# A change to a kernel

A Trainium2 kernel in raw Bass. Each change is traced through the code before it is run; then its result is given, and at the end why.

## The inputs

From the reference program:

~~~python
D_MODEL = 1024
BATCH = 1
SEQ = 256
DEPTH = 2
DEC_BATCH = 8
DEC_SEQ = 8
PAST_LEN = 2048
PAGE_SIZE = 128
HEAD_DIM = 128
DN_HEADS = 4
MOBA_HEADS = 4
DN_WIDTH = DN_HEADS * HEAD_DIM
MOBA_WIDTH = MOBA_HEADS * HEAD_DIM
MIX_WIDTH = DN_WIDTH + MOBA_WIDTH
DN_CONV = 4
DN_CHUNK = 64
MOBA_BLOCK = 256
MOBA_TOPK = 3
MOBA_QCHUNK = 32
SC_CONV = 3
FFN_CONV = 3
D_FF = 2816
N_ATT_LAYERS = (DEPTH + 1) // 2
N_CONV_LAYERS = DEPTH // 2
OFF_DN_QKV = 0
OFF_DN_Z = 3 * DN_WIDTH
OFF_DN_BETA = OFF_DN_Z + DN_WIDTH
OFF_DN_A = OFF_DN_BETA + DN_HEADS
OFF_MB_QKV = OFF_DN_A + DN_HEADS
IN_MIX_WIDTH = OFF_MB_QKV + 3 * MOBA_WIDTH
DEEPNORM_ALPHA = (2.0 * DEPTH) ** 0.25
DEEPNORM_BETA = (8.0 * DEPTH) ** -0.25
LN_EPS = 1e-5
NORM_EPS = 1e-6
NEG_INF = -1e30
kernel_name = "hybrid_gdn_moba_shortconv_step"
~~~

The reference program's inputs, by name, type and shape:

~~~text
x_prompt: float32 [1, 256, 1024]
x_sample: float32 [8, 8, 1024]
cache_k: float32 [1, 160, 128, 4, 128]
cache_v: float32 [1, 160, 128, 4, 128]
state_dn: float32 [1, 8, 4, 128, 128]
state_dn_conv: float32 [1, 8, 3, 1536]
state_sc_conv: float32 [1, 8, 2, 1024]
state_ffn_conv: float32 [2, 8, 2, 2816]
page_table: int32 [8, 16]
w_in_mix: float32 [1, 1024, 3592]
dn_conv_w: float32 [1, 4, 1536]
dn_a_log: float32 [1, 4]
dn_dt_bias: float32 [1, 4]
dn_norm_w: float32 [1, 128]
w_out_mix: float32 [1, 1024, 1024]
w_in_sc: float32 [1, 1024, 3072]
sc_conv_w: float32 [1, 3, 1024]
w_out_sc: float32 [1, 1024, 1024]
ln_mix_g: float32 [2, 1024]
ln_mix_b: float32 [2, 1024]
w_up: float32 [2, 1024, 5632]
ffn_conv_w: float32 [2, 3, 2816]
w_down: float32 [2, 2816, 1024]
ln_ffn_g: float32 [2, 1024]
ln_ffn_b: float32 [2, 1024]
~~~

## The kernel

This version passes the check below. Parts that the changes do not touch are left out, as marked.

~~~python
from contextlib import ExitStack
import concourse.bass as bass
from concourse import mybir
F32 = mybir.dt.float32
F32R = mybir.dt.float32r
I32 = mybir.dt.int32
ALU = mybir.AluOpType
ACT = mybir.ActivationFunctionType
AX = mybir.AxisListType
P = 128
D = 1024
KD = D // P
SEQ, NB, NT = 256, 8, 8
SMP = NB * NT
TOK = SEQ + SMP
H, HD = 4, 128
# ... lines 17 to 44 left out
PA_DN, PA_SC, PA_LMG, PA_LMB, PA_NW, PA_N = 0, 48, 72, 88, 104, 105
# ... lines 46 to 51 left out
v_hi v_lo v_mm o_row o_mm o_hi o_lo
# ... lines 53 to 59 left out
    def up(self, ins, name):
        self.made.append(name)
        assert self.names[len(self.made) - 1] == name, (name, len(self.made))
        ins.then_inc(self.sem, 1)
    def wait(self, eng, name):
        eng.wait_ge(self.sem, self.value[name])
# ... lines 66 to 70 left out
invu16 vn0 vn2 o0 st0 o2 ks1 stS0 vn1 stS1 o1 st1 stS2 stS3 oss0 oss1 oss2 oss3 kvT0 kvT1 kvT2 ps0 ps1 kvT3 kvT4 kvT5
pT0 pT1 pT2 po0 po1 f0_hist mean0 stat0 f0_tail0 f0_tail1 f0_tail2 f0_tail3 f0_tail4 f0_tail5 mean1 stat1
sc_hist sc_tail0 sc_tail1 f1_hist mean2 stat2 f1_tail0 f1_tail1 f1_tail2 f1_tail3 f1_tail4 f1_tail5 mean3 stat3 yT0
yT1 yT2 yT3 yT4 yT5
""".split(),
    "act": """
# ... lines 77 to 84 stand in the diff
msq3 lnv3 rstd3 ln3_0 ln3_1 ln3_2 ln3_3 ln3_4 ln3_5 ln3_6 ln3_7 y1 y3 y5
""".split(),
    "dve": """
gz xl0 xres0 xl1 xres1 xl2 xres2 xl3 xres3 xl4 xres4 xl5 xres5 xl6 xl7 xres6 xres7 ba gxa gx gone beta gsp g ug2
# ... lines 89 to 95 stand in the diff
r2_0 r2_1 r2_2 r2_3 r2_4 r2_5 r2_6 r2_7 mean2 vara2 var2 centred2
t2_2_0 t2_2_1 t2_2_2 xl2_0 t2_2_3 xl2_1 t2_2_4 xl2_2 t2_2_5 t2_2_6 xl2_4 t2_2_7 xl2_5 xl2_7 r3_0 r3_1 r3_2 r3_3 r3_4 r3_5 r3_6 r3_7 mean3 vara3 var3 centred3
t2_3_0 t2_3_1 t2_3_2 t2_3_3 t2_3_4 t2_3_5 t2_3_6 t2_3_7 y0 y2 y4
""".split(),
    "pool": """
# ... lines 101 to 115 left out
def trunk_program(nc, a, o):
    ctx = ExitStack()
    with ctx:
# ... lines 119 to 121 left out
        bank = [ctx.enter_context(nc.psum_tensor(f"bank{i}", [P, 512], F32)) for i in range(8)]
        raw = sb("raw", [P, 2 * KD * 512])
        hi = sb("hi", [P, 2, KD, 256], F32R)
        lo = sb("lo", [P, 2, KD, 256], F32R)
        xh = sb("xh", [P, KD, TOK], F32R)
        xl = sb("xl", [P, KD, TOK], F32R)
        xres = sb("xres", [P, KD, TOK])
        par = sb("par", [P, 3, P])
        ident = sb("ident", [P, P])
# ... lines 131 to 154 left out
        zsb = sb("zsb", [P, H, TOK], stack=s1)
# ... lines 156 to 178 left out
        qg = sb("qg", [P, H, TOK], stack=s2)
# ... lines 180 to 186 left out
        vring = sb("vring", [P, 4, 2, 512], stack=s3)
# ... lines 188 to 205 left out
        voh = sb("voh", [SMP, 512], F32R, stack=s3)
        vol = sb("vol", [SMP, 512], F32R, stack=s3)
# ... lines 208 to 225 left out
        PE, AC, DV, PO = step["pe"], step["act"], step["dve"], step["pool"]
# ... lines 227 to 257 left out
        oT = qk3[:, 0:4, 0:TOK]
# ... lines 259 to 264 left out
        def vec(pack, row):
            return par[:, pack, row:row + 1]
        par2 = par[:, :, :].rearrange("p a c -> p (a c)")
        l2n = sc0[:, 0:8 * LD].rearrange("p (c w) -> p c w", w=LD)
# ... lines 269 to 281 stand in the diff
        ALL, VALL = NB * UNITS, NB * VUNITS
        VALUES = {8: (1, 0), 10: (1, 1), 12: (1, 2), 14: (1, 3), 0: (2, 4), 2: (2, 5), 4: (2, 6), 5: (2, 7)}
        ROUND_V = {3: (1, 0), 5: (1, 1), 8: (1, 2), 10: (1, 3), 12: (1, 4), 14: (1, 5), 0: (2, 6), 2: (2, 7)}
        LAST_V = VALL - VUNITS
# ... lines 286 to 312 left out
        def _(sp_):
# ... lines 314 to 317 left out
            def slot_free(n):
                sp_.wait_ge(s["lo_done"], 2 * (n - 1))
                sp_.wait_ge(s["raw_in"], 32 * n)
            def load_whole(n, src, nk=KD):
                sp_.dma_start(weight(n)[:, 0:nk, :], src).then_inc(s["raw_in"], 32)
            sp_.dma_start(ptab[:, :], a["page_table"].rearrange("(a b) n -> a (b n)", a=1)).then_inc(s["pt_in"], 16)
            for landed, x in (("xleft_in", slice(0, 512)), ("xtok_in", slice(512, D))):
                sp_.dma_start(xtok[:, 0:2, x], a["x_prompt"][0].rearrange("(t p) d -> p t d", p=P)[:, :, x])\
                    .then_inc(s[landed], 16)
                sp_.dma_start(xtok[0:SMP, 2, x], a["x_sample"].rearrange("b t d -> (b t) d")[:, x]).then_inc(s[landed], 16)
            sp_.dma_start(weight(0)[:, :, 0:256], w_mix[:, :, 0:256]).then_inc(s["first_in"], 16)
            sp_.dma_start(weight(0)[:, :, 256:512], w_mix[:, :, 256:512]).then_inc(s["raw_in"], 32)
            for n in range(1, SLOT_MIX):
                if n == 1:
                    sp_.wait_ge(s["raw_in"], 32)
                if n > 1:
                    slot_free(n)
                c0 = 512 * n if n < 4 else 2056 + 512 * (n - 4)
                load_whole(n, w_mix[:, :, c0:c0 + 512])
            slot_free(S_OUT)
            load_whole(S_OUT, w_out[:, :, 0:512])
            sp_.wait_ge(s["pt_in"], 16)
            listed = {}
            def load_list(n):
                _, x = nc.values_load_multi_w_load_instructions(ptab[0:1, 4 * n:4 * n + 4], engines=[sp_.engine], min_val=0,
# ... lines 343 to 345 left out
            def load_pair(out, cache, landed, n):
                for u in range(2):
                    x = listed[2 * n + u]
                    sp_.dma_start(out[:, u, :], cache[bass.ds(x, 1)].rearrange("o p h d -> (o p) (h d)")).then_inc(s[landed], 16)
            for n in range(4 * NB + V_LAG // 2):
                if n < 4 * NB:
                    load_list(n)
                if n == 0:
                    PE.wait(sp_, "o1")
                    DV.wait(sp_, "qg1")
                if n == 1:
                    PE.wait(sp_, "stS2")
                if n == 2:
                    sp_.wait_ge(s["stores"], 16 * 7)
                if n < 4 * NB:
                    after(sp_, "kT_mm", 4 * (n - KS) + 4)
# ... lines 362 to 368 stand in the diff
                        after(sp_, "v_lo", m - VS + 1)
                        load_pair(vpages[m % VS], a["cache_v"][0], f"v_in{m % VS}", m)
# ... lines 371 to 377 stand in the diff
                w_up = a["w_up"][layer].rearrange("(k p) c -> p k c", p=P)
                w_dn = a["w_down"][layer].rearrange("(k p) c -> p k c", p=P)
                with sp_.Fori(0, SLOT_FFN) as i:
                    slot_free(i + S_UP[layer])
                    w = weight(i + S_UP[layer])
                    sp_.dma_start(w[:, :, 0:256], w_up[:, :, bass.ds(i * 256, 256)]).then_inc(s["raw_in"], 16)
                    sp_.dma_start(w[:, :, 256:512], w_up[:, :, bass.ds(i * 256 + DFF, 256)]).then_inc(s["raw_in"], 16)
                with sp_.Fori(0, 2) as i:
# ... lines 386 to 391 left out
            with sp_.Fori(0, 4) as i:
                slot_free(i + S_SC)
                w = weight(i + S_SC)
                sp_.dma_start(w[:, :, 0:256], w_sc[:, :, bass.ds(i * 256 + D, 256)]).then_inc(s["raw_in"], 16)
                sp_.dma_start(w[:, :, 256:512], w_sc[:, :, bass.ds(i * 256 + 2 * D, 256)]).then_inc(s["raw_in"], 16)
            with sp_.Fori(0, 2) as i:
                slot_free(i + (S_SC + 4))
                load_whole(i + (S_SC + 4), w_sc[:, :, bass.ds(i * 512, 512)])
            with sp_.Fori(0, SLOT_OUT) as i:
# ... lines 401 to 403 left out
            for i in range(6):
                half, tile = divmod(i, 3)
                x = slice(512 * half, 512 * half + 512)
                (AC if i % 2 else DV).wait(sp_, f"y{i}")
                y = o["y_p"][0, P * tile:P * tile + P, x] if tile < 2 else o["y_s"].rearrange("b t d -> (b t) d")[:, x]
                sp_.dma_start(y, hraw_y(tile)[:, x]).then_inc(s["y_out"], 16)
            sp_.wait_ge(s["y_out"], 16 * 6)
        @block.gpsimd
        def _(pool):
# ... lines 413 to 420 left out
            link(pool.memset(ident[:], 0.0))
            select(ident[:], [[-1, P]], 0, 1, 1.0, ALU.not_equal)
            PO.up(pool.memset(ones[:], 1.0), "ident_done")
            PAR = [(a["dn_conv_w"].rearrange("l k (c p) -> (l k c) p", p=P), 0, PA_DN, 48),
# ... lines 425 to 427 left out
                   (a["dn_norm_w"], 0, PA_NW, 1),
# ... lines 429 to 520 left out
            def queries_lo(b):
                pool.wait_ge(s["q_hi"], b + 1)
                pool.tensor_tensor(query_rows(b, 96), query_fp(b), query_rows(b, 32), ALU.subtract).then_inc(s["q_lo"], 1)
            DV.wait(pool, "rowc")
# ... lines 525 to 531 left out
            for n in range(LAST_V):
                pool.wait_ge(s["v_hi"], n + 1)
                pool.tensor_tensor(vls[n % 3], vpages[n % VS], vhs[n % 3], ALU.subtract).then_inc(s["v_lo"], 1)
# ... lines 535 to 557 left out
            def normed_lo(n, pack, row):
# ... lines 559 to 566 left out
                for m in range(KD):
                    if m not in POOL_X:
                        DV.wait(pool, f"xl{n}_{m}")
# ... lines 570 to 612 left out
        def _(act):
            def copy(out, in_):
                return act.activation(out, in_, ACT.Copy)
            def split_hi(n, p, landed="raw_in", count=32):
                act.wait_ge(s[landed], 32 * n + count)
                act.wait_ge(s["chunk_done"], 4 * n + (2 * p - 2 + CREDIT))
                copy(hi[:, p], weight(n)[:, :, 256 * p:256 * p + 256]).then_inc(s["hi_done"], 1)
# ... lines 620 to 652 left out
            mix_slot(3, lambda j: act.activation(zsb[:, j, :], bank[j][:, 0:TOK], ACT.Silu).then_inc(s["rel_act"], 1))
# ... lines 654 to 661 left out
            def to_heads(i):
                return lambda j: copy(mbh[:, 4 * i + j, :], bank[j][:, 0:TOK]).then_inc(s["rel_act"], 1)
# ... lines 664 to 695 left out
            for place_, t in enumerate(ORDER):
# ... lines 697 to 700 left out
                AC.up(act.activation(gate(EGC, t, n), gate(GC, t, n), ACT.Exp), f"egc{t}")
                act.activation(gate(KD_, t, n), gate(KD_, t, n), ACT.Exp)
                if t < 2:
                    act.activation(gate(EGL, t), gate(GL, t), ACT.Exp)
                else:
                    act.activation(eglS[:, :], small[:, 8:40], ACT.Exp)
# ... lines 707 to 709 left out
                if t:
                    AC.up(act.activation(t4(vnew[:, 0:H * n]), gcb[:, 0:H * n].rearrange("p (h c) -> p h c", h=H),
                                         ACT.Exp), f"egcb{t}")
                act.activation(dsc[0][0:n, 0:H * n], dsc[0][0:n, 0:H * n], ACT.Exp)
                AC.up(act.activation(dsc[1][0:n, 0:H * n], dsc[1][0:n, 0:H * n], ACT.Exp, scale=-1.0), f"decay{t}")
# ... lines 715 to 718 left out
                if t == LAST:
                    PE.wait(act, "ksT")
                    for u in range(2):
                        ins = copy(kq[:, 256 * u:256 * u + 256].rearrange("p (a t) -> p a t", t=NT),
                                   bank[7][:, :].rearrange("p (a u t) -> p a u t", u=2, t=NT)[:, :, u, :])
                    AC.up(ins, "ksTsb")
            for n, (l, t) in enumerate(INV):
                sz = TILES[t][1]
                if l == 0:
                    continue
                PE.wait(act, f"invw{n}")
                AC.up(copy(wsb[t][0:sz, 0:H * sz], bank[(0, 3, 6)[t]][0:sz, 0:H * sz]), f"wsb{n}")
            PE.wait(act, "vn0")
            AC.up(copy(vnew[:, :], bank[0][:, :]), "vnsb0")
            PE.wait(act, "vn2")
            AC.up(copy(vnewS, bank[7][0:SMP, :]), "vnsb2")
            PE.wait(act, "o0")
            AC.up(copy(oT[:, :, 0:128], t4(bank[1][:, :])), "oT0")
            PE.wait(act, "st0")
            PE.wait(act, "vn1")
            AC.up(copy(vnew[:, :], bank[0][:, :]), "vnsb1")
            PE.wait(act, "o1")
            AC.up(copy(oT[:, :, 128:256], t4(bank[1][:, :])), "oT1")
            for h in range(H):
                DV.wait(act, "oT2")
                AC.wait(act, "oT1")
                AC.up(act.activation(qg[:, h, :], oT[:, h, :], ACT.Square), f"osq{h}")
            def o_logs(hs):
                for h in hs:
                    PE.wait(act, f"oss{h}")
                    AC.up(act.activation(qg[:, h, :], bank[6 + h % 2][:, 0:TOK], ACT.Ln, scale=1.0 / HD, bias=eps6[:, 0:1]),
                          f"oln{h}")
            def kv_rows(cs):
                for i in cs:
                    n = TILES[i % 3][1]
# ... lines 754 to 783 stand in the diff
                    AC.wait(act, "kvtok5")
                    AC.up(copy(voh[:, :], kvtok[0:SMP, 1, 2, :]), "voh")
            def kT_hi(n):
                act.wait_ge(s["kT_mm"], n + 1)
                after(act, "s_mm", n - 2)
                copy(kTh[:, n % 3, :], bank[n % 3][:, :]).then_inc(s["kT_hi"], 1)
            def queries(b):
                act.wait_ge(s["q_fp"], b + 1)
                copy(query_rows(b, 32), query_fp(b)).then_inc(s["q_hi"], 1)
            def v_hi(n):
# ... lines 794 to 797 left out
                copy(vhs[n % 3], vpages[n % VS]).then_inc(s["v_hi"], 1)
            def exponentials(c):
                act.wait_ge(s["shifted"], c + 1)
                after(act, "pT_mm", c)
                act.activation(prob[0:32, 512:576], sbias[0:32, c % 2, 512:576], ACT.Exp, bias=shift[0:32, 2:3],
                               accum_out=dn[0:32, 2:3])
                for i in range(2):
                    x = slice(BLK * i, BLK * i + BLK)
                    ins = act.activation(prob[:, x], sbias[:, c % 2, x], ACT.Exp, bias=shift[:, i:i + 1],
                                         accum_out=dn[:, i:i + 1])
                ins.then_inc(s["p_exp"], 1)
            def turned(c):
                act.wait_ge(s["pT_mm"], c + 1)
                after(act, "v_mm", VUNITS * c)
                copy(pTs[:, 0:NPG, 0, :], bank[6][:, :].rearrange("p (j r) -> p j r", r=32))
                copy(pTs[0:SMP, NPG, 0, :], pTown_b).then_inc(s["pT_hi"], 1)
            def out_rows(d):
# ... lines 815 to 817 left out
                act.activation(orow[:, :], bank[5][0:SMP, :], ACT.Identity, scale=rinv[:, 2 * (d % 2) + 1:2 * (d % 2) + 2])\
                   .then_inc(s["o_row"], 1)
            def out_hi(d):
                act.wait_ge(s["o_mm"], d + 1)
                copy(xh[:, 4:8, SEQ + NT * d:SEQ + NT * d + NT], bank[6][:, 0:32].rearrange("p (h t) -> p h t", h=H))\
                    .then_inc(s["o_hi"], 1)
            o_logs((0, 1))
            queries(0)
            queries(1)
            kT_hi(0)
            kT_hi(1)
            for b in range(NB + 2):
# ... lines 830 to 837 stand in the diff
                        out_rows(b - 2)
                    if u == 7 and 1 <= b <= NB:
                        turned(b - 1)
                    if u in ROUND_V and 0 <= b - ROUND_V[u][0] < NB:
# ... lines 842 to 846 left out
            act.wait_ge(s["v_mm"], VALL)
# ... lines 848 to 853 left out
            def norm(n, gpack, grow, bpack, brow, following):
# ... lines 855 to 860 left out
                AC.up(act.activation(lnt[:, 3, :], lnt[:, 3, :], ACT.Exp, scale=-0.5), f"rstd{n}")
                for m in range(KD):
# ... lines 863 to 865 left out
                    out, name = (xh, f"lnh{n}_{m}") if n < 3 else (xres, f"ln{n}_{m}")
                    AC.up(act.activation(out[:, m, :], xres[:, m, :], ACT.Identity, bias=vec(bpack, brow + m)), name)
            cb3 = cb[:, :].rearrange("p (c w) -> p c w", w=WF)
            def history(name, n):
                PE.wait(act, f"{name}_hist")
                PO.wait(act, f"{name}_zero")
                AC.up(copy(cb3[:, 0:n, 258:338].rearrange("p c (b s) -> p c b s", s=10)[:, :, :, 0:2],
                           bank[6][:, 0:16 * n].rearrange("p (c b k) -> p c b k", c=n, b=NB)), f"{name}_hist")
            def tails(name, n, groups):
                for g in groups:
                    w = min(512, P * n - 512 * g)
                    PE.wait(act, f"{name}_tail{g}")
                    AC.up(copy(rows[0:18, 512 * g:512 * g + w], bank[TAIL_BANK[g % 3]][0:18, 0:w]), f"{name}_tail{g}")
            def feed_forward(layer):
                base = S_UP[layer]
                act.preload_act_table(ACT.Gelu)
                with act.Fori(0, SLOT_FFN) as i:
                    for j in (0, 1):
                        chunk(i + base, j)
                        copy(cb[:, bass.ds((2 * i + j) * WF + 2, SEQ)], bank[j][:, 0:SEQ])
                        copy(cb[:, bass.ds((2 * i + j) * WF + 258, 80)].rearrange("p (b s) -> p b s", s=10)[:, :, 2:10],
# ... lines 887 to 892 left out
                    for j in (0, 1):
                        act.wait_ge(s["h_done"], 2 * i + (KF * layer + j + 3))
                        copy(hh[:, bass.ds(2 * i + j, 1), :], hraw[:, j:j + 1, :]).then_inc(s["hh_done"], 1)
# ... lines 896 to 929 left out
            with act.Fori(0, 4) as i:
                n = i + S_SC
                for j in (0, 1):
                    chunk(n, j)
                    act.wait_ge(s["sc_prod"], 2 * i + (j + 1))
                    copy(hraw[:, j, :], bank[j][:, 0:TOK]).then_inc(s["rel_act"], 1)
# ... lines 936 to 955 left out
        def _(dve):
# ... lines 957 to 962 left out
            def tt(out, a_, b_, op):
                return dve.tensor_tensor(out, a_, b_, op)
# ... lines 965 to 969 left out
            for k in range(KD):
                if k == 6:
                    split_lo(0, 0)
                AC.wait(dve, f"xh{k}")
# ... lines 974 to 1051 left out
            for place_, t in enumerate(ORDER):
# ... lines 1053 to 1082 left out
                if t == 1:
                    AC.wait(dve, "egcb1")
                    DV.up(tt(qg[:, :, 128:256], qk3[:, 0:4, 128:256], t4(vnew[:, :]), ALU.mult), "qg1")
# ... lines 1086 to 1093 left out
            for n, (l, t) in enumerate(INV):
                sz = TILES[t][1]
                w, u, v = ((0, 1, 2), (3, 4, 5), (6, 7, 7))[t]
                if l == 0:
                    PE.wait(dve, f"invw{n}")
                    PO.wait(dve, f"lm{n}")
                    tt(t4(TT[t]), mid(ident[0:sz, 0:sz], H), t4(bank[w][0:sz, 0:H * sz]), ALU.subtract)
                    DV.up(tt(t4(T_[t]), mid(ident[0:sz, 0:sz], H), t4(lmb[n % 2][0:sz, 0:H * sz]), ALU.subtract), f"inv{n}")
                else:
                    PE.wait(dve, f"invu{n}")
                    off = 256 if t == 2 else 0
                    if l < (6, 6, 2)[t]:
                        tt(T_[t], T_[t], bank[u][0:sz, 0:H * sz], ALU.subtract)
                    DV.up(tt(TT[t], TT[t], bank[v][0:sz, off:off + H * sz], ALU.subtract), f"inv{n}")
# ... lines 1108 to 1139 left out
            DV.up(tt(oT[:, :, SEQ:TOK].rearrange("p h (b t) -> p h b t", t=NT),
# ... lines 1141 to 1151 left out
            def prompt(u):
                if u == 0:
                    DV.wait(dve, "spread")
                    DV.wait(dve, "oT2")
# ... lines 1156 to 1196 stand in the diff
                                 xh[:, 4:8, 128 * t:128 * t + 128], ALU.subtract), f"pol{t}")
                    AC.wait(dve, "voh")
                    DV.up(tt(vol[:, :], kvtok[0:SMP, 1, 2, :], voh[:, :], ALU.subtract), "vol")
            dve.memset(qp[:, :, :].bitcast(F32), 0.0)
            DV.up(dve.memset(qpf[:, :, :], 0.0), "rowc0")
            dve.memset(dn[:, :], 0.0)
            for i in range(2):
                tt(fold[:, 32 * i:32 * i + 32], ident[:, 0:32], ident[:, 32:64], ALU.add)
            DV.up(tt(prob[:, 0:32], ident[:, 64:96], ident[:, 96:128], ALU.add), "foldb")
            DV.wait(dve, "foldb")
            for i in range(2):
                ins = tt(fold[:, 32 * i:32 * i + 32], fold[:, 32 * i:32 * i + 32], prob[:, 0:32], ALU.add)
            DV.up(ins, "rowc")
            DV.wait(dve, "rowc")
# ... lines 1211 to 1215 left out
            def kT_lo(n):
                dve.wait_ge(s["kT_hi"], n + 1)
                tt(kTl[:, n % 3, :], bank[n % 3][:, :], kTh[:, n % 3, :], ALU.subtract).then_inc(s["kT_lo"], 1)
            def bias(b, pr):
                dve.wait_ge(s["s_mm"], b * UNITS + (8 * pr + 8))
                after(dve, "p_exp", b - 1)
                q = slice(64 * pr, 64 * pr + 64)
                dve.scalar_tensor_tensor(out=sbias[q, b % 2, 0:512], in0=bank[3 + pr][0:64, :], scalar=SCALE,
                                         in1=keyb[q, :], op0=ALU.mult, op1=ALU.add).then_inc(s["bias_hi"], 1)
            def bias_lo(b, pr):
# ... lines 1226 to 1228 left out
                q = slice(64 * pr, 64 * pr + 64)
# ... lines 1230 to 1260 left out
            def shifts(c):
# ... lines 1262 to 1267 left out
                for g in range(4):
                    tt(shift[32 * g:32 * g + 32, 0:2], pen_b[:, 2 * g:2 * g + 2], r1[:, 0:1].to_broadcast([32, 2]), ALU.subtract)
                dve.tensor_scalar(shift[0:32, 2:3], r1[:, 0:1], -1.0, None, ALU.mult).then_inc(s["shifted"], 1)
            def turned(c):
                dve.wait_ge(s["pT_hi"], c + 1)
                tt(pTs[:, 0:NPG, 1, :], bank[6][:, :].rearrange("p (j r) -> p j r", r=32), pTs[:, 0:NPG, 0, :], ALU.subtract)
                tt(pTs[0:SMP, NPG, 1, :], pTown_b, pTs[0:SMP, NPG, 0, :], ALU.subtract).then_inc(s["pT_lo"], 1)
# ... lines 1275 to 1279 left out
            def out_lo(d):
                dve.wait_ge(s["o_hi"], d + 1)
                x = slice(SEQ + NT * d, SEQ + NT * d + NT)
                tt(xl[:, 4:8, x], bank[6][:, 0:32].rearrange("p (h t) -> p h t", h=H), xh[:, 4:8, x], ALU.subtract)\
                    .then_inc(s["o_lo"], 1)
            def v_lo(n):
                dve.wait_ge(s["v_hi"], n + 1)
                tt(vls[n % 3], vpages[n % VS], vhs[n % 3], ALU.subtract).then_inc(s["v_lo"], 1)
            kT_lo(0)
            kT_lo(1)
            for b in range(NB + 2):
# ... lines 1291 to 1298 stand in the diff
                            bias_lo(b - 1, 1)
                        if u == 1:
                            maxima(b - 1)
                        if u == 2:
# ... lines 1303 to 1320 left out
                    if u in ROUND_V:
                        n = (b - ROUND_V[u][0]) * VUNITS + ROUND_V[u][1]
                        if LAST_V <= n < VALL:
                            if n == LAST_V:
                                dve.wait_ge(s["v_lo"], LAST_V)
                            v_lo(n)
# ... lines 1327 to 1333 left out
            def norm(n, gpack, grow, bpack, brow, following):
                def centre(m):
                    return tt(xres[:, m, :], xres[:, m, :], lnt[:, 4, :], ALU.subtract)
                def scaled(m):
                    if m >= KD - 2:
                        PO.wait(dve, f"centred{n}_{m}")
                    DV.up(dve.scalar_tensor_tensor(out=xres[:, m, :], in0=xres[:, m, :], scalar=vec(gpack, grow + m),
                                                   in1=lnt[:, 3, :], op0=ALU.mult, op1=ALU.mult), f"t2_{n}_{m}")
                def rest(m):
                    if n < 3 and m not in POOL_X:
                        DV.wait(dve, f"t2_{n}_{m}")
                        AC.wait(dve, f"lnh{n}_{m}")
                        DV.up(dve.scalar_tensor_tensor(out=xl[:, m, :], in0=xres[:, m, :], scalar=vec(bpack, brow + m),
                                                       in1=xh[:, m, :], op0=ALU.add, op1=ALU.subtract), f"xl{n}_{m}")
# ... lines 1348 to 1353 left out
                DV.up(tt(lnt[:, 3, :], bank[5][:, 0:TOK], lnt[:, 2, :], ALU.subtract), f"vara{n}")
# ... lines 1355 to 1478 left out
        def _(pe):
# ... lines 1480 to 1520 left out
            def mix_slot(i, **kw):
                project(i, xh, xl, KD, lambda j: pe.wait_ge(s["rel_act"], 4 * i + (j + 1)), lambda k: DV.wait(pe, f"xl{k}"), **kw)
# ... lines 1523 to 1592 left out
            def second_panel(k0, nk):
                project(6, xh, xl, nk, lambda j: pe.wait_ge(s["rel_act"], 24 + (j + 1)), nothing, k0, k0 == 0, k0 + nk == KD,
# ... lines 1595 to 1653 left out
            def outputs(t):
                AC.wait(pe, f"vnsb{t}")
                for h in range(H):
                    q = slice(P * h, P * h + P)
                    ins = mm(bank[1][:, q], vnew[:, q], IN[t][:, q], True, t == 0)
                    if t:
                        ins = mm(bank[1][:, q], spr[:, q], qg[:, h, P:2 * P], False, True)
                PE.up(ins, f"o{t}")
                for h in range(H):
                    q = slice(P * h, P * h + P)
# ... lines 1664 to 1686 left out
            for h in range(H):
                q = slice(P * h, P * h + P)
# ... lines 1689 to 1698 left out
            def o_sums(hs):
                for h in hs:
# ... lines 1701 to 1704 left out
                    PE.up(mm(bank[6 + h % 2][:, 0:TOK], ones[:, :], qg[:, h, :]), f"oss{h}")
            o_sums((0, 1))
            def kv_rows(cs):
                for i in cs:
                    at, n = TILES[i % 3]
                    for h in range(H):
                        ins = pe.transpose(bank[5 + i % 3][0:n, P * h:P * h + P], mbh[:, 4 + 4 * (i // 3) + h, at:at + n],
                                           ident[:, :])
                    PE.up(ins, f"kvT{i}")
            def prompt(stage):
                if stage == "sums":
                    o_sums((2, 3))
                if stage == "kv0":
                    AC.wait(pe, "oln3")
                    kv_rows(range(3))
                if stage == "scores":
                    AC.wait(pe, "kvtok2")
                    for h in range(H):
                        ins = mm(bank[5][:, P * h:P * h + P], mbh[:, h, 0:P], mbh[:, 4 + h, 0:P])
                    PE.up(ins, "ps0")
                    for h in range(H):
                        ins = mm(bank[6 + h // 2][:, 256 * (h % 2):256 * (h % 2) + 256], mbh[:, h, P:2 * P],
                                 mbh[:, 4 + h, 0:2 * P])
                    PE.up(ins, "ps1")
# ... lines 1729 to 1740 stand in the diff
                    for t in range(2):
                        for h in range(H):
                            for c in range(t + 1):
                                ins = mm(bank[5 + t][:, P * h:P * h + P], kvtok[:, 1, c, P * h:P * h + P],
                                         pT[:, 512 * (t + c) + P * h:512 * (t + c) + P * h + P], c == 0, c == t)
                        PE.up(ins, f"po{t}")
            AC.wait(pe, "vnsb1")
            AC.wait(pe, "oT1")
            DV.wait(pe, "rowc")
            def transpose(n):
                g, h = divmod(n, H)
                if h == 0:
                    pe.wait_ge(s[f"k_in{g % KS}"], 64 * (g // KS + 1))
                after(pe, "kT_lo", n - 2)
                for j in range(4):
                    ins = pe.transpose(bank[n % 3][:, P * j:P * j + P], kpages[g % KS][:, j, P * h:P * h + P], ident[:, :])
                ins.then_inc(s["kT_mm"], 1)
            def score(n):
                x, g, h = n // UNITS % 2, n // H, n % H
                pe.wait_ge(s["q_lo"], n // UNITS + 1)
# ... lines 1761 to 1778 left out
            def turn(c):
# ... lines 1780 to 1782 left out
                for j in range(4):
                    pe.transpose(bank[6][:, P * j:P * j + P], prob[:, P * j:P * j + P], ident[:, :])
                pe.transpose(pTown_b, prob[0:32, 512:576], ident[0:32, 0:32])
                mm(den_b, fold[:, :], dn[:, :]).then_inc(s["pT_mm"], 1)
            def values(n):
                d, w = divmod(n, VUNITS)
# ... lines 1789 to 1791 left out
                pe.wait_ge(s["v_lo"], n + 1)
# ... lines 1793 to 1797 left out
                if w == VUNITS - 1:
                    mm(bank[5][0:32, :], pTs[0:SMP, NPG, 0, :], vol[:, :], False, False)
                    ins = mm(bank[5][0:64, :], pTs[0:SMP, NPG, :, :].rearrange("p u r -> p (u r)"), voh[:, :], False, True)
# ... lines 1801 to 1810 left out
            for b in range(NB + 2):
                for u in range(UNITS):
                    n = b * UNITS + u
                    if n < ALL and u % 2 == 0:
                        for x in (n + 2, n + 3):
                            if x < ALL:
# ... lines 1817 to 1824 stand in the diff
                        values((b - VALUES[u][0]) * VUNITS + VALUES[u][1])
                    if u == 6 and 1 <= b <= NB:
                        if b == 1:
                            DV.wait(pe, "pol1")
                        turn(b - 1)
# ... lines 1830 to 1835 stand in the diff
            def stats(n):
                def mean(x, start, stop):
                    return mm(bank[4][:, 0:TOK], onesD[:, :], x, start, stop)
                def square(x, start, stop):
# ... lines 1840 to 1852 left out
            def normed_ready(n, k):
                if k in POOL_X:
                    PO.wait(pe, f"x{n}_{k}")
                else:
                    DV.wait(pe, f"xl{n}_{k}")
            hist_loads = [1]
            def history(name, n):
                hist_loads[0] += 1
                pe.wait_ge(s["hist_in"], 16 * hist_loads[0])
                for c in range(n):
                    ins = pe.transpose(bank[6][:, 16 * c:16 * c + 16], rows[32:48, P * c:P * c + P], ident[32:48, 32:48])
                PE.up(ins, f"{name}_hist")
            def tails(name, n, groups):
                PO.wait(pe, f"{name}_last")
                for g in groups:
                    if g >= 3:
                        AC.wait(pe, f"{name}_tail{g - 3}")
                    for c in range(4 * g, min(n, 4 * g + 4)):
                        ins = pe.transpose(bank[TAIL_BANK[g % 3]][0:18, P * (c % 4):P * (c % 4) + P],
                                           last2[:, 18 * c:18 * c + 18], ident[:, :])
                    PE.up(ins, f"{name}_tail{g}")
            def feed_forward(layer, n):
                base = S_UP[layer]
                with pe.Fori(0, SLOT_FFN) as i:
# ... lines 1877 to 1881 left out
                    project(i + base, xh, xl, KD, free, lambda k: normed_ready(n - 1, k))
# ... lines 1883 to 1901 left out
            project(S_OUT, xh, xl, 4, nothing, nothing, 4, False, True, (0,), 4)
            project(S_OUT, xh, xl, KD, nothing, nothing, panels=(1,))
            history("f0", KF)
            project(S_OUT + 1, xh, xl, KD, lambda j: DV.wait(pe, f"r0_{j}"), nothing)
# ... lines 1906 to 1954 left out
~~~

## The check

Each version is built for the chip and then run in the instruction-level simulator with its race detector on. The run must end, and the outputs must be finite and agree with the reference within bounds. A version can fail by a data race, a semaphore race, a deadlock, NaN or inf, wrong values, a read of memory that it has not written, or a refusal by the build. The simulator fills memory that was never written with NaN and refuses most reads of bytes that still belong to an earlier tile.

## Change 1, to the kernel above

~~~diff
--- before.py
+++ after.py
@@ -77,8 +77,8 @@
 xh0 xh1 xh2 xh3 xh4 xh5 xh6 xh7 par0 par1 par2 hist silu gexp dntail0 dntail1 dntail2 gln l2sq0 l2sq1 l2sq2 l2sq3
 l2sq4 l2sq5 l2sq6 l2sq7 ssln0 ssln1 ssln2 ssln3 rn0 ssln4 ssln5 ssln6 ssln7 rn1 egc2 egcb2 decay2 egc0 decay0
 egc1 egcb1 decay1 ksTsb wsb3 wsb4 wsb5 wsb6 wsb7 wsb8 wsb9 wsb10 wsb11 wsb12 wsb13 wsb14 wsb15 wsb16 vnsb0 vnsb2 oT0
-vnsb1 oT1 osq0 osq1 osq2 osq3 oln0 oln1 oln2 oln3 orn mixh_done kvtok0 kvtok1 kvtok2 kvtok3 kvtok4 kvtok5 pexp0 pexp1
-pexp2 pexp3 pexp4 pexp5 pexp6 pexp7 pTsb0 pTsb1 pTsb2 poh0 poh1 voh sq0_0 sq0_1 sq0_2 sq0_3 sq0_4 sq0_5
+vnsb1 oT1 osq0 osq1 osq2 osq3 oln0 oln1 oln2 oln3 orn0 orn1 kvtok0 kvtok1
+mixh0 kvtok2 mixh1 pexp0 pexp1 pexp2 pexp3 pexp4 pexp5 kvtok3 pexp6 pexp7 kvtok4 kvtok5 pTsb0 pTsb1 pTsb2 poh0 poh1 voh sq0_0 sq0_1 sq0_2 sq0_3 sq0_4 sq0_5
 sq0_6 sq0_7 msq0 lnv0 rstd0 lnh0_0 lnh0_1 lnh0_2 lnh0_3 lnh0_4 lnh0_5 lnh0_6 lnh0_7 f0_hist f0_tail0 f0_tail1 f0_tail2 f0_tail3 f0_tail4 f0_tail5 sq1_0 sq1_1 sq1_2 sq1_3 sq1_4 sq1_5 sq1_6
 sq1_7 msq1 lnv1 rstd1 lnh1_0 lnh1_1 lnh1_2 lnh1_3 lnh1_4 lnh1_5 lnh1_6 lnh1_7 sc_hist sch0 sch1 sch2 sch3 sch4 sch5 sch6 sch7 sc_tail0 sc_tail1 sq2_0 sq2_1 sq2_2 sq2_3 sq2_4 sq2_5 sq2_6
 sq2_7 msq2 lnv2 rstd2 lnh2_0 lnh2_1 lnh2_2 lnh2_3 lnh2_4 lnh2_5 lnh2_6 lnh2_7 f1_hist f1_tail0 f1_tail1 f1_tail2 f1_tail3 f1_tail4 f1_tail5 sq3_0 sq3_1 sq3_2 sq3_3 sq3_4 sq3_5 sq3_6 sq3_7
@@ -89,7 +89,8 @@
 qknorm qkn gcl2 cumsb2 dmax2 dmat2 ug0 mask2 La2 intra2 L2 tok2 qg2 gcl0 cumsb0 dmax0 dmat0 ug1 mask0 La0 intra0 L0
 tok0 gcl1 cumsb1 dmax1 dmat1 mask1 La1 intra1 L1 tok1 qg1 inv0 inv1 inv2 rhsa2 rhs2 spread inv3 inv4 inv5 inv6 inv7 inv8
 inv9 inv10 inv11 inv12 inv13 inv14 inv15 inv16 vnm0 state0 rhsa1 rhs1 vnm1 oT2 stS0 vnm2 statea state1 stS1 vnm3 stS2
-stS3 rowc0 foldb rowc on1 mixo mixl_done plog0 pmaxa0 pmax0 plog1 pmaxa1 pmax1 prec0 pnorm0 prec1 pnorm1 pol0 pol1 vol
+stS3 rowc0 foldb rowc on10 on11 mixo0 mixo1 mixl0 mixl1
+plog0 pmaxa0 pmax0 plog1 pmaxa1 pmax1 prec0 pnorm0 prec1 pnorm1 pol0 pol1 vol
 r0_0 r0_1 r0_2 r0_3 r0_4 r0_5 r0_6 r0_7 mean0 vara0 var0 centred0
 t2_0_0 t2_0_1 t2_0_2 xl0_0 t2_0_3 xl0_1 t2_0_4 xl0_2 t2_0_5 t2_0_6 xl0_4 t2_0_7 xl0_5 xl0_7 r1_0 r1_1 r1_2 r1_3 r1_4 r1_5 r1_6 r1_7 mean1 vara1 var1 centred1
 t2_1_0 t2_1_1 t2_1_2 xl1_0 t2_1_3 xl1_1 t2_1_4 xl1_2 t2_1_5 t2_1_6 xl1_4 t2_1_7 xl1_5 xl1_7 scp0 schl0 scp1 schl1 scp2 schl2 scp3 schl3 scp4 schl4 scp5 schl5 scp6 schl6 scp7 schl7 sc_gated
@@ -269,13 +270,13 @@
         vr = vring[:, :, :, :].rearrange("p a j c -> p (a j c)")
         pl0 = vr[:, 0:512].rearrange("p (h c) -> p h c", h=H)
         pl1 = vr[:, 512:1536].rearrange("p (h c) -> p h c", h=H)
-        pT = vr[:, 1536:3072]
-        PROMPT = {0: "sums", 1: "kv0", 4: "scores", 6: "kv1", 11: "turn", 13: "values"}
+        pT = vr[:, 2048:3584]
+        PROMPT = {0: "sums", 2: "kv0", 7: "scores", 10: "kv1", 15: "turn", 17: "turn1", 19: "values"}
         vh = hi[:, 1].rearrange("p k c -> p (k c)").rearrange("p (w j c) -> p w j c", w=2, c=512)
         vl = lo[:, 1].rearrange("p k c -> p (k c)").rearrange("p (w j c) -> p w j c", w=2, c=512)
         spare_raw = raw[:, 0:4096].rearrange("p (j c) -> p j c", c=512)
         kpages = [kring[:, 1], kring[:, 0], spare_raw[:, 0:4]]
-        vpages = [vring[:, i] for i in range(4)] + [spare_raw[:, 4:6], spare_raw[:, 6:8]]
+        vpages = [spare_raw[:, 4:6], spare_raw[:, 6:8]] + [vring[:, i] for i in range(4)]
         KS, VS = len(kpages), len(vpages)
         V_LAG = 12
         UNITS, VUNITS = 16, 8
@@ -362,7 +363,9 @@
                     k = kpages[n % KS]
                     load_pair(k[:, 0:2], a["cache_k"][0], f"k_in{n % KS}", 2 * n)
                     load_pair(k[:, 2:4], a["cache_k"][0], f"k_in{n % KS}", 2 * n + 1)
-                if n == V_LAG // 2:
+                if n == V_LAG // 2 + 1:
+                    PE.wait(sp_, "pT2")
+                if n == V_LAG // 2 + 2:
                     PE.wait(sp_, "po1")
                 for m in (2 * n - V_LAG, 2 * n - V_LAG + 1):
                     if m >= 0:
@@ -371,7 +374,7 @@
                         listed.pop(2 * m), listed.pop(2 * m + 1)
             sp_.wait_ge(s["stores"], 16 * 11)
             sp_.wait_ge(s["kT_mm"], ALL)
-            sp_.wait_ge(s["v_lo"], VALL - 4)
+            sp_.wait_ge(s["v_lo"], VALL - 2)
             slot_free(S_OUT + 1)
             load_whole(S_OUT + 1, w_out[:, :, 512:1024])
             def feed_forward(layer):
@@ -754,30 +757,38 @@
                     PE.wait(act, f"kvT{i}")
                     AC.up(copy(kvtok[0:n, i // 3, i % 3, :], bank[5 + i % 3][0:n, :]), f"kvtok{i}")
             def prompt(u):
-                if u == 0:
-                    o_logs((2, 3))
+                if u in (0, 1):
+                    o_logs((2 + u,))
+                if u == 1:
                     act.preload_act_table(ACT.Exp)
+                if u in (2, 3):
+                    x = slice(2 * u - 4, 2 * u - 2)
                     AC.wait(act, "oln3")
-                    AC.up(act.activation(qg[:, :, :], qg[:, :, :], ACT.Exp, scale=-0.5), "orn")
-                if u == 3:
-                    DV.wait(act, "mixo")
-                    AC.up(copy(xh[:, 0:4, :], oT), "mixh_done")
+                    AC.up(act.activation(qg[:, x, :], qg[:, x, :], ACT.Exp, scale=-0.5), f"orn{u - 2}")
+                if u == 5:
                     act.wait_ge(s["stores"], 16 * 7)
-                    kv_rows(range(3))
-                if u == 7:
-                    kv_rows(range(3, 6))
-                if u in (8, 9):
-                    for h in range(H):
-                        t, i = u - 8, 4 * (u - 8) + h
+                    DV.wait(act, "on11")
+                    kv_rows((0, 1))
+                if u in (6, 7):
+                    x = slice(2 * u - 12, 2 * u - 10)
+                    DV.wait(act, f"mixo{u - 6}")
+                    AC.up(copy(xh[:, x, :], oT[:, x, :]), f"mixh{u - 6}")
+                if u == 6:
+                    kv_rows((2,))
+                if 9 <= u <= 12:
+                    for i in (2 * u - 18, 2 * u - 17):
+                        t, h = divmod(i, H)
                         DV.wait(act, f"pmax{t}")
                         x = pl0[:, h, :] if t == 0 else pl1[:, h, :]
                         AC.up(act.activation(x, x, ACT.Exp, bias=pst[:, 0, i:i + 1], accum_out=pst[:, 1, i:i + 1]),
                               f"pexp{i}")
-                if u == 12:
-                    for g in range(3):
+                if 11 <= u <= 13:
+                    kv_rows((u - 8,))
+                if u in (16, 18):
+                    for g in ((0, 1) if u == 16 else (2,)):
                         PE.wait(act, f"pT{g}")
-                        AC.up(copy(pT[:, 512 * g:512 * g + 512], bank[5 + g][:, :]), f"pTsb{g}")
-                if u == 15:
+                        AC.up(copy(pT[:, 512 * g:512 * g + 512], bank[(5, 6, 5)[g]][:, :]), f"pTsb{g}")
+                if u == 20:
                     for t in range(2):
                         PE.wait(act, f"po{t}")
                         AC.up(copy(xh[:, 4:8, 128 * t:128 * t + 128], t4(bank[5 + t][:, :])), f"poh{t}")
@@ -830,8 +841,7 @@
                 for u in range(UNITS):
                     if b * UNITS + u + 2 < ALL:
                         kT_hi(b * UNITS + u + 2)
-                    if b == 0:
-                        prompt(u)
+                    prompt(b * UNITS + u)
                     if u == 4 and 1 <= b <= NB:
                         exponentials(b - 1)
                     if u == 6 and 2 <= b:
@@ -1156,41 +1166,44 @@
                     for i in range(4):
                         dve.tensor_scalar(keyb[:, PAGE * i:PAGE * i + PAGE], c128[:, :], spread[:, i:i + 1], spread[:, 4:5],
                                           ALU.subtract, ALU.mult)
-                if u == 1:
-                    AC.wait(dve, "orn")
-                    DV.up(tt(oT, oT, qg[:, :, :], ALU.mult), "on1")
-                if u == 2:
-                    DV.wait(dve, "on1")
-                    DV.up(dve.scalar_tensor_tensor(out=oT, in0=oT, scalar=vec(0, PA_NW), in1=zsb[:, :, :], op0=ALU.mult,
-                                                   op1=ALU.mult), "mixo")
-                if u == 4:
-                    AC.wait(dve, "mixh_done")
-                    DV.up(tt(xl[:, 0:4, :], oT, xh[:, 0:4, :], ALU.subtract), "mixl_done")
-                if u == 5:
+                if u in (3, 4):
+                    x = slice(2 * u - 6, 2 * u - 4)
+                    AC.wait(dve, f"orn{u - 3}")
+                    DV.up(tt(oT[:, x, :], oT[:, x, :], qg[:, x, :], ALU.mult), f"on1{u - 3}")
+                if u in (5, 6):
+                    x = slice(2 * u - 10, 2 * u - 8)
+                    DV.wait(dve, f"on1{u - 5}")
+                    DV.up(dve.scalar_tensor_tensor(out=oT[:, x, :], in0=oT[:, x, :], scalar=vec(0, PA_NW), in1=zsb[:, x, :],
+                                                   op0=ALU.mult, op1=ALU.mult), f"mixo{u - 5}")
+                if u in (7, 8):
+                    x = slice(2 * u - 14, 2 * u - 12)
+                    AC.wait(dve, f"mixh{u - 7}")
+                    DV.up(tt(xl[:, x, :], oT[:, x, :], xh[:, x, :], ALU.subtract), f"mixl{u - 7}")
+                if u == 8:
                     PE.wait(dve, "ps0")
                     DV.up(dve.scalar_tensor_tensor(out=pl0, in0=t4(bank[5][:, :]), scalar=SCALE, in1=promptb[:, :, 128:256],
                                                    op0=ALU.mult, op1=ALU.add), "plog0")
-                if u == 6:
+                if u == 9:
                     PE.wait(dve, "ps1")
                     for q in range(2):
                         ins = dve.scalar_tensor_tensor(out=pl1[:, 2 * q:2 * q + 2, :],
                                                        in0=bank[6 + q][:, :].rearrange("p (h c) -> p h c", h=2), scalar=SCALE,
                                                        in1=promptb[:, 2 * q:2 * q + 2, :], op0=ALU.mult, op1=ALU.add)
                     DV.up(ins, "plog1")
-                if u in (5, 6):
-                    t, x = u - 5, (pl0, pl1)[u - 5]
+                if u in (8, 10):
+                    t, x = (u - 8) // 2, (pl0, pl1)[(u - 8) // 2]
                     DV.wait(dve, f"plog{t}")
                     DV.up(dve.tensor_reduce(pst[:, 2, 4 * t:4 * t + 4], x, AX.X, ALU.max), f"pmaxa{t}")
                     DV.wait(dve, f"pmaxa{t}")
                     DV.up(dve.tensor_scalar(pst[:, 0, 4 * t:4 * t + 4], pst[:, 2, 4 * t:4 * t + 4], -1.0, None, ALU.mult),
                           f"pmax{t}")
-                if u in (10, 11):
-                    t, x = u - 10, (pl0, pl1)[u - 10]
+                if u in (11, 13):
+                    t, x = (u - 11) // 2, (pl0, pl1)[(u - 11) // 2]
                     AC.wait(dve, f"pexp{4 * t + 3}")
                     DV.up(dve.reciprocal(pst[:, 2, 4 * t:4 * t + 4], pst[:, 1, 4 * t:4 * t + 4]), f"prec{t}")
                     DV.wait(dve, f"prec{t}")
                     DV.up(tt(x, x, last(pst[:, 2, 4 * t:4 * t + 4], 128 + 128 * t), ALU.mult), f"pnorm{t}")
-                if u == 15:
+                if u == 20:
                     for t in range(2):
                         AC.wait(dve, f"poh{t}")
                         DV.up(tt(xl[:, 4:8, 128 * t:128 * t + 128], t4(bank[5 + t][:, :]),
@@ -1291,8 +1304,7 @@
                 for u in range(UNITS):
                     if b * UNITS + u + 2 < ALL:
                         kT_lo(b * UNITS + u + 2)
-                    if b == 0:
-                        prompt(u)
+                    prompt(b * UNITS + u)
                     if 1 <= b <= NB:
                         if u == 0:
                             bias(b - 1, 1)
@@ -1729,12 +1741,16 @@
                 if stage == "kv1":
                     DV.wait(pe, "plog1")
                     kv_rows(range(3, 6))
-                if stage == "turn":
+                if stage in ("turn", "turn1"):
                     AC.wait(pe, "kvtok5")
                     for g, (x, c0, t) in enumerate(((pl0, 0, 0), (pl1, 0, 1), (pl1, P, 1))):
+                        if (g < 2) != (stage == "turn"):
+                            continue
                         DV.wait(pe, f"pnorm{t}")
+                        if g == 2:
+                            AC.wait(pe, "pTsb0")
                         for h in range(H):
-                            ins = pe.transpose(bank[5 + g][:, P * h:P * h + P], x[:, h, c0:c0 + P], ident[:, :])
+                            ins = pe.transpose(bank[(5, 6, 5)[g]][:, P * h:P * h + P], x[:, h, c0:c0 + P], ident[:, :])
                         PE.up(ins, f"pT{g}")
                 if stage == "values":
                     AC.wait(pe, "pTsb2")
@@ -1817,8 +1833,8 @@
                                 transpose(x)
                         for x in (n, n + 1):
                             score(x)
-                    if b == 0 and u in PROMPT:
-                        prompt(PROMPT[u])
+                    if n in PROMPT:
+                        prompt(PROMPT[n])
                     if u in VALUES and 0 <= b - VALUES[u][0] < NB:
                         if (b, u) == (1, 8):
                             DV.wait(pe, "vol")
@@ -1830,6 +1846,8 @@
                     if u == 9 and 2 <= b:
                         outputs_of(b - 2)
                     if u == 14 and b < NB:
+                        if b == 0:
+                            AC.wait(pe, "kvtok5")
                         own_scores(b)
                     if (b, u) == (NB, 1):
                         project(S_OUT, xh, xl, 4, nothing, nothing, stop=False, panels=(0,), ends=False)
~~~

### Trace

1. Hunks in order.
- The act name list: `orn`, `mixh_done` become `orn0 orn1`, `mixh0 mixh1`; the kvtok and pexp names are interleaved.
- The dve name list: `on1`, `mixo`, `mixl_done` become pairs.
- `pT` moves to vring columns 2048:3584. `PROMPT` is spread over 0..19. `vpages` now starts with the two spare_raw pages.
- SP: the single `po1` wait at n = 6 becomes `pT2` at n = 7 and `po1` at n = 8. The final `v_lo` wait rises to VALL-2.
- act `prompt`: work spread over units 0..20. The pT copies use banks 5, 6, 5.
- act loop, dve `prompt` and dve loop: called with `b * UNITS + u`.
- PE: `turn` is split and pT2 goes to bank 5. The lookup is `n in PROMPT`. `own_scores(0)` waits for `kvtok5`.

2. `up` asserts the name order. The act trips give: 0 oln2; 1 oln3; 2, 3 orn0, orn1; 5 kvtok0, kvtok1; 6 mixh0, kvtok2; 7 mixh1; 9 pexp0-1; 10 pexp2-3; 11 pexp4-5, kvtok3; 12 pexp6-7, kvtok4; 13 kvtok5; 16 pTsb0-1; 18 pTsb2; 20 poh0, poh1, voh. The list reads the same.

3. The dve trips give: 3, 4 on10, on11; 5, 6 mixo0, mixo1; 7 mixl0; 8 mixl1, plog0, pmaxa0, pmax0; 9 plog1; 10 pmaxa1, pmax1; 11 prec0, pnorm0; 13 prec1, pnorm1; 20 pol0, pol1, vol. This is the list. PE gives oss2-3, kvT0-2, ps0-1, kvT3-5, pT0, pT1 (n=15), pT2 (n=17), po0, po1 (n=19), also as listed.

4. Can the spread stall? At even n PE issues transposes n+2, n+3 and scores n, n+1. The kT_lo values these need come from dve units up to n-1, so act and dve prompts up to n-2 must be complete.
- PE 8 needs act prompt 6: kvT2 from PE 2, mixo0 from dve 5. Met.
- PE 10 needs dve prompt 8: ps0 from PE 7. Met. Its kv1 waits for plog1, dve 9, whose ps1 is from PE 7.
- PE 14 needs act prompt 12: kvT4 from PE 10. Its own wait, kvtok5, is act 13: `kT_hi(15)` needs kT_mm 16, issued at PE 12, and 13 scores; PE 12 made 14.
- PE 15 waits for pnorm1 (dve 13), which waits for pexp7 (act 12). Met.
- PE 17 waits for pTsb0 (act 16). `kT_hi(18)` needs kT_mm 19, from PE 16. Met.
- PE 19 waits for pTsb2 (act 18), which needs pT2 from PE 17 and transposes 20 from PE 18.
- PE 22 needs prompt 20, whose po1 is from PE 19.
No cycle appears in the printed lines.

5. SP. At n = 7, k page 7 is issued before the pT2 wait and needs kT_mm 4*(7-3)+4 = 20, reached at PE 16. PE 17 then needs no page beyond 4 or 5. At n = 8, kT_mm 24 comes from PE 20, after po1. V page 0 is first rounded at act 19 (`ROUND_V` 3: (1, 0)) and was loaded at n = 6, whose k load needs kT_mm 16. `v_hi(2)` at act 24 needs the n = 7 load; `v_hi(4)` at act 28 needs n = 8. All are reachable.

6. Does a V load overwrite prompt data? m = 0, 1 go to spare_raw rows 4:8. m = 2, 3 go to vring 0, 1, columns 0:2048, holding pl0 (0:512) and pl1 (512:1536). Their last reads are the pT transposes, and pT2 is waited for. m = 4, 5 go to columns 2048:4096, holding pT at 2048:3584, last read by po1, which is waited for. With pT at the old 1536 the m = 3 load would have hit it; the move closes that.

7. Are spare_raw rows 4:8 free at n = 6? SP has already waited for stS2 and seven stores at n = 1 and 2, and kT_mm 16 puts PE past everything before its loop, including project 6, which reads the splits of slot 6. `S_OUT` is loaded separately from the slot that holds the spare pages, since k page 2 already lives there. Whether another alias sits in those columns is in left-out lines.

8. End of the ring: VALL = 64 and VS = 6. Pages 0 and 1 are last used by m = 60 and 61, so `v_lo` must reach 62 = VALL-2. w = 5 is rounded at b = 8, u = 14, with no need of `S_OUT + 1`. Closed.

9. PSUM banks.
- Bank 6 and 7 oss2/oss3 are read by oln2/oln3; kv0 waits for oln3.
- Scores in 5, 6, 7 wait for kvtok2, which follows kvtok0 and kvtok1.
- kv1 waits for plog1, after plog0.
- pT0 and pT1 in 5 and 6 wait for kvtok5. pT2 in 5 waits for pTsb0.
- po0 and po1 wait for pTsb2, which follows pTsb1.
- `turn(0)` at n = 22 waits for pol1; `values(0)` at n = 24 waits for vol.
The Trainium skill's page on PSUM says any two engines on one bank and quadrant collide. pTsb1 can read bank 6 while pT2 fills bank 5: different banks. The bank of `own_scores` is left out; the new kvtok5 wait and the evacuation of pT2 from bank 7 fit bank 7.

10. Halved operands. orn reads qg after `AC.wait(act, "oln3")`, and oln3 implies both late sums were read. on1x waits for orn x, mixo x for on1x, mixh x for mixo x, mixl x for mixh x. Slices `2*u-6`, `2*u-10`, `2*u-14` on dve and `2*u-4`, `2*u-12` on act all give 0:2 then 2:4. No same-engine read after write goes unwaited: mixl reads oT through mixh, which followed mixo. The Ln to Exp order holds: the preload follows oln3.

11. Is kvtok written too early? Formerly kvtok0 followed mixo; now kvtok0 and kvtok1 only follow on11, while mixo0 and mixo1 may still read zsb and oT. In the earlier order kvtok could be written before mixl read oT, so kvtok does not share oT. qg is fully read by on11. zsb would be at risk only if kvtok overlays it; the allocation of kvtok is left out, so this stays open.

12. Output readiness: `project(S_OUT, ..)` has no wait on mixl. mixl1 precedes plog0 on dve and PE waits for plog1, a later count of the same semaphore, so both xl halves and, through them, both xh halves are ready. pol and vol are waited for at n = 22 and 24.

13. Late prompt beside the round: at act 20 `prompt` precedes `exponentials(0)`, and dve 20 waits only for poh and voh. `v_hi(0)` at act 19 and pool's `v_lo(0)` now run before vol; their buffers 0 are in hi and lo panel 1, while the third slot's place is left out, and `v_hi(2)` at act 24 follows voh on act. pol reads banks and xh only. Nothing printed collides.

14. Weighing: names, counts, banks, the V ring and the waits agree. The riskiest new access is the V load into vring 0 and 1 while pT is alive, closed by `PE.wait(sp_, "pT2")` with pT at 2048. What remains is aliasing of kvtok with zsb and the bank of `own_scores`, both unseen. The forecast is that the version passes.

Verdict before the run: it passes the check (chance of passing: 79 in 100).

### Result

The version passed the check. It also gave the right result on a Trainium2 chip.

## Why change 1 passed

A near version failed with a data race:

~~~text
RaceCondition: Single-core race (core 0)
WRITE(raw) without proper synchronization with prior op WRITE(raw) that updates v_in0 to 336, but this WRITE only waited on v_in0 >= 320. Both are SDMA packets (numbered per (queue, engine) ring, over the whole run, in the order their producers registered them): prior is packets on HWDGE queue of SP (qSPDynamicHW) engines 0,1,2,3,4,5,6,7,8,9,10,11,12,13,14,15 (#262 on engine 0); current is packets on HWDGE queue of SP (qSPDynamicHW) engines 0,1,2,3,4,5,6,7,8,9,10,11,12,13,14,15 (#270 on engine 0): same ring (engine 0), but no packet from #262 up to (not including) #270 carries DMB or WB, and a [cut]
[cut]
~~~

From that version to this one:

~~~diff
--- before.py
+++ after.py
@@ -375,5 +375,5 @@
             sp_.wait_ge(s["stores"], 16 * 11)
             sp_.wait_ge(s["kT_mm"], ALL)
-            sp_.wait_ge(s["v_lo"], VALL - 4)
+            sp_.wait_ge(s["v_lo"], VALL - 2)
             slot_free(S_OUT + 1)
             load_whole(S_OUT + 1, w_out[:, :, 512:1024])
~~~

The riskiest edit is the reordered list `vpages = [spare_raw[:, 4:6], spare_raw[:, 6:8]] + [vring[:, i] for i in range(4)]`. With VS = 6 and VALL = 64, the two raw pages are now used last by m = 60 and 61; before, as indices 4 and 5, by m = 58 and 59. So the old wait, `VALL - 4` = 60, was exact for the old order. It covers roundings 0 to 59 only.

The new `sp_.wait_ge(s["v_lo"], VALL - 2)` asks for 62. Rounding m waits for its page's load, so 62 shows that loads 60 and 61 have landed and been read.

The near version kept 60. Each load adds 32 to its semaphore, and m = 0, 6, ..., 54 are ten loads, 320. The first DMA of m = 60 takes `v_in0` to 336. The message names exactly that write to `raw` against a later one that knew only 320. The later one is likely `load_whole(S_OUT + 1, ...)`; the message does not name it.

The deciding rule is in the message and agrees with the Trainium skill's DMA page: two DMAs on one ring are not ordered in their writes, and on this HWDGE queue of SP only a completion semaphore orders them. The near version was not run on a chip. The same hunk's `pT = vr[:, 2048:3584]` keeps pT clear of the m = 3 page at columns 1024:2048.

The trace in hindsight. The forecast was right. Step 8 decided it: "`v_lo` must reach 62 = VALL-2" is the very bound whose absence failed the near version. Steps 7, 9, 11 and 13 leaned on left-out lines: what else lies in the spare raw columns, the bank of `own_scores`, whether kvtok overlays zsb, and the third rounding buffer. The simulator's pass shows no race reported at any of these places in its run, and the chip run gave the right result; the hidden allocations themselves remain unprinted. Step 8 did not say that a smaller wait would race with the load itself, only that the pages' last use must be over, but its bound covers both.

To carry over. When the order of buffers in a ring changes, recompute which trip last uses each buffer that aliases other storage, and check that the wait before that storage is refilled counts past that trip, since DMAs on one queue do not order their writes.
